# Group 1's first normalisation moved into group 0's routing stage, with an early x load into the arena, and expert-row gathers released by a new index semaphore

A Trainium2 kernel in raw Bass, reviewed for correctness before it was run.

## The reference

~~~python
import jax
import jax.numpy as jnp
from jax import lax
import numpy as np
D_MODEL = 1024
BATCH = 1
SEQ = 1024
DEPTH = 1
DEC_BATCH = 1
DEC_SEQ = 64
PAST_LEN = 1024
CHUNK = 64
N_PAST_CHUNKS = 8
ATTN_REACH = N_PAST_CHUNKS * CHUNK
BAND = (N_PAST_CHUNKS + 1) * CHUNK
N_HEADS_A = 8
HEAD_DIM_A = 64
D_ATTN = N_HEADS_A * HEAD_DIM_A
REL_CLIP = 256
N_REL = 2 * REL_CLIP + 1
ATTN_SCALE = HEAD_DIM_A ** -0.5
N_HEADS_B = 4
DK_B = 128
DV_B = 128
D_RNN = N_HEADS_B * DK_B
IN_WIDTHS = (D_ATTN, D_ATTN, D_ATTN, D_RNN, D_RNN, D_RNN, D_RNN, D_MODEL, D_MODEL)
D_IN = sum(IN_WIDTHS)
IN_SPLITS = tuple(sum(IN_WIDTHS[:i + 1]) for i in range(len(IN_WIDTHS) - 1))
PEER_HEADS = 8
N_KEYS = 128
N_EXPERTS = N_KEYS * N_KEYS
PEER_HALF = 128
PEER_TOPK = 16
PEER_BLOCK = 128
EPS = 1e-6
kernel_name = 'streaming_hybrid_bandattn_hgrn2_peer'
def rmsnorm(x, gain):
    xf = x.astype(jnp.float32)
    y = xf * lax.rsqrt(jnp.mean(xf * xf, axis=-1, keepdims=True) + EPS)
    return (y * gain.astype(jnp.float32)).astype(x.dtype)
def mixer_proj(x, norm_g, w_in, lb):
    b, t, _ = x.shape
    z = rmsnorm(x, norm_g) @ w_in
    q_a, k_a, v_a, f_b, i_b, q_b, g_b, gate_a, gate_b = jnp.split(z, IN_SPLITS, axis=-1)
    def heads_a(a):
        return a.reshape(b, t, N_HEADS_A, HEAD_DIM_A)
    def heads_b(a):
        return a.reshape(b, t, N_HEADS_B, -1).transpose(0, 2, 1, 3).astype(jnp.float32)
    lbh = lb.reshape(N_HEADS_B, 1, DK_B)
    fg = lbh + (1.0 - lbh) * jax.nn.sigmoid(heads_b(f_b))
    logf = jnp.log(fg)
    k_b = 1.0 - fg
    qb = jax.nn.silu(heads_b(q_b))
    vb = heads_b(i_b)
    return heads_a(q_a), heads_a(k_a), heads_a(v_a), qb, k_b, vb, logf, g_b, gate_a, gate_b
def band_attention_prompt(q, k, v, rel_bias):
    b, s, h, d = q.shape
    nc = s // CHUNK
    qc = q.reshape(b, nc, CHUNK, h, d)
    pad = ((0, 0), (ATTN_REACH, 0), (0, 0), (0, 0))
    kc = jnp.pad(k, pad).reshape(b, nc + N_PAST_CHUNKS, CHUNK, h, d)
    vc = jnp.pad(v, pad).reshape(b, nc + N_PAST_CHUNKS, CHUNK, h, d)
    kb = jnp.concatenate([kc[:, i:i + nc] for i in range(N_PAST_CHUNKS + 1)], axis=2)
    vb = jnp.concatenate([vc[:, i:i + nc] for i in range(N_PAST_CHUNKS + 1)], axis=2)
    t_idx = jnp.arange(CHUNK)[:, None]
    j_idx = jnp.arange(BAND)[None, :]
    dist = ATTN_REACH + t_idx - j_idx
    bias = rel_bias[:, jnp.clip(dist, -REL_CLIP, REL_CLIP) + REL_CLIP].astype(jnp.float32)
    key_pos = (jnp.arange(nc)[:, None] - N_PAST_CHUNKS) * CHUNK + j_idx
    scores = jnp.einsum('bnthd,bnjhd->bnhtj', qc, kb).astype(jnp.float32) * ATTN_SCALE + bias
    scores = jnp.where((key_pos >= 0)[None, :, None, None, :], scores, -jnp.inf)
    p = jax.nn.softmax(scores, axis=-1).astype(v.dtype)
    return jnp.einsum('bnhtj,bnjhd->bnthd', p, vb).reshape(b, s, h, d)
def band_attention_step(q, k_new, v_new, k_cache, v_cache, rel_bias):
    past = k_cache.shape[1]
    t = q.shape[1]
    keys = jnp.concatenate([k_cache.astype(k_new.dtype), k_new], axis=1)
    vals = jnp.concatenate([v_cache.astype(v_new.dtype), v_new], axis=1)
    dist = past + jnp.arange(t)[:, None] - jnp.arange(past + t)[None, :]
    bias = rel_bias[:, jnp.clip(dist, -REL_CLIP, REL_CLIP) + REL_CLIP].astype(jnp.float32)
    scores = jnp.einsum('bthd,bjhd->bhtj', q, keys).astype(jnp.float32) * ATTN_SCALE + bias
    p = jax.nn.softmax(scores, axis=-1).astype(vals.dtype)
    return jnp.einsum('bhtj,bjhd->bthd', p, vals)
def hgrn2_chunk(s0, q, k, v, logf):
    t = q.shape[2]
    cum = jnp.cumsum(logf, axis=2)
    causal = jnp.arange(t)[:, None] >= jnp.arange(t)[None, :]
    decay = jnp.exp(jnp.where(causal[..., None], cum[:, :, :, None, :] - cum[:, :, None, :, :], -jnp.inf))
    attn = jnp.einsum('bhtk,bhsk,bhtsk->bhts', q, k, decay)
    o = jnp.einsum('bhtk,bhkv->bhtv', q * jnp.exp(cum), s0) + jnp.einsum('bhts,bhsv->bhtv', attn, v)
    last = cum[:, :, -1:, :]
    s_new = jnp.exp(last[:, :, 0, :])[..., None] * s0 + jnp.einsum('bhsk,bhsv->bhkv', k * jnp.exp(last - cum), v)
    return s_new, o
def hgrn2_prompt(q, k, v, logf):
    b, h, s, _ = q.shape
    nc = s // CHUNK
    def to_chunks(a):
        return a.reshape(b, h, nc, CHUNK, a.shape[-1]).transpose(2, 0, 1, 3, 4)
    s0 = jnp.zeros((b, h, DK_B, DV_B), jnp.float32)
    def step(state, inp):
        return hgrn2_chunk(state, *inp)
    s_fin, o = lax.scan(step, s0, (to_chunks(q), to_chunks(k), to_chunks(v), to_chunks(logf)))
    return s_fin, o.transpose(1, 2, 0, 3, 4).reshape(b, h, s, DV_B)
def peer(x, w_query, sub_keys, u_tab, v_tab):
    shp = x.shape
    xt = x.reshape(-1, D_MODEL)
    n = xt.shape[0]
    q = (xt @ w_query).reshape(n, PEER_HEADS, 2, PEER_HALF)
    s = jnp.einsum('nhpd,phkd->nhpk', q, sub_keys).astype(jnp.float32)
    sv, si = lax.top_k(s, PEER_TOPK)
    comb = (sv[:, :, 0, :, None] + sv[:, :, 1, None, :]).reshape(n, PEER_HEADS, PEER_TOPK * PEER_TOPK)
    cv, ci = lax.top_k(comb, PEER_TOPK)
    i1 = jnp.take_along_axis(si[:, :, 0], ci // PEER_TOPK, axis=-1)
    i2 = jnp.take_along_axis(si[:, :, 1], ci % PEER_TOPK, axis=-1)
    idx = i1 * N_KEYS + i2
    gate = jax.nn.softmax(cv, axis=-1)
    pad = (-n) % PEER_BLOCK
    nb = (n + pad) // PEER_BLOCK
    xt_p = jnp.pad(xt, ((0, pad), (0, 0))).reshape(nb, PEER_BLOCK, D_MODEL)
    idx_p = jnp.pad(idx, ((0, pad), (0, 0), (0, 0))).reshape(nb, PEER_BLOCK, PEER_HEADS, PEER_TOPK)
    gate_p = jnp.pad(gate, ((0, pad), (0, 0), (0, 0))).reshape(nb, PEER_BLOCK, PEER_HEADS, PEER_TOPK)
    def block(args):
        xb, ib, gb = args
        hid = jax.nn.gelu(jnp.einsum('nd,nhkd->nhk', xb, u_tab[ib]).astype(jnp.float32), approximate=False)
        return jnp.einsum('nhk,nhkd->nd', (gb * hid).astype(v_tab.dtype), v_tab[ib])
    out = lax.map(block, (xt_p, idx_p, gate_p))
    return out.reshape(-1, D_MODEL)[:n].reshape(shp).astype(x.dtype)
def finish_layer(x, o_a, o_b, g_b, gate_a, gate_b, hgrn_g, w_a, w_b, w_out,
                 norm_ffn, w_query, sub_keys, u_tab, v_tab):
    b, t, _ = x.shape
    oa = o_a.reshape(b, t, D_ATTN)
    ob = o_b.transpose(0, 2, 1, 3)
    ob = ob * lax.rsqrt(jnp.mean(ob * ob, axis=-1, keepdims=True) + EPS) * hgrn_g.astype(jnp.float32)
    ob = ob * jax.nn.silu(g_b.reshape(b, t, N_HEADS_B, DV_B).astype(jnp.float32))
    ob = ob.reshape(b, t, D_RNN).astype(x.dtype)
    merged = jax.nn.sigmoid(gate_a) * (oa @ w_a) + jax.nn.sigmoid(gate_b) * (ob @ w_b)
    h = x + merged @ w_out
    return h + peer(rmsnorm(h, norm_ffn), w_query, sub_keys, u_tab, v_tab)
def setup_inputs(seed: int = 0) -> dict:
    key = jax.random.key(seed)
    ks = jax.random.split(key, 20)
    def nrm(k, shape, scale):
        return jax.random.normal(k, shape, jnp.float32) * scale
    a_len = min(ATTN_REACH, PAST_LEN)
    return {
        'x_prompt': nrm(ks[0], (BATCH, SEQ, D_MODEL), 1.0),
        'x_sample': nrm(ks[1], (DEC_BATCH, DEC_SEQ, D_MODEL), 1.0),
        'cache_attn_k': nrm(ks[2], (DEPTH, DEC_BATCH, a_len, N_HEADS_A, HEAD_DIM_A), 1.0),
        'cache_attn_v': nrm(ks[3], (DEPTH, DEC_BATCH, a_len, N_HEADS_A, HEAD_DIM_A), 1.0),
        'state_hgrn': nrm(ks[4], (DEPTH, DEC_BATCH, N_HEADS_B, DK_B, DV_B), 0.5),
        'norm_mix': 1.0 + nrm(ks[5], (DEPTH, D_MODEL), 0.05),
        'w_in': nrm(ks[6], (DEPTH, D_MODEL, D_IN), D_MODEL ** -0.5),
        'rel_bias': nrm(ks[7], (DEPTH, N_HEADS_A, N_REL), 0.2),
        'lb_logits': nrm(ks[8], (DEPTH + 1, D_RNN), 0.1),
        'hgrn_norm': 1.0 + nrm(ks[9], (DEPTH, N_HEADS_B, DV_B), 0.05),
        'w_branch_a': nrm(ks[10], (DEPTH, D_ATTN, D_MODEL), D_ATTN ** -0.5),
        'w_branch_b': nrm(ks[11], (DEPTH, D_RNN, D_MODEL), D_RNN ** -0.5),
        'w_out': nrm(ks[12], (DEPTH, D_MODEL, D_MODEL), D_MODEL ** -0.5),
        'norm_ffn': 1.0 + nrm(ks[13], (DEPTH, D_MODEL), 0.05),
        'peer_query': nrm(ks[14], (DEPTH, D_MODEL, PEER_HEADS * 2 * PEER_HALF), D_MODEL ** -0.5),
        'peer_subkeys': nrm(ks[15], (DEPTH, 2, PEER_HEADS, N_KEYS, PEER_HALF), PEER_HALF ** -0.5),
        'peer_u': nrm(ks[16], (DEPTH, N_EXPERTS, D_MODEL), D_MODEL ** -0.5),
        'peer_v': nrm(ks[17], (DEPTH, N_EXPERTS, D_MODEL), PEER_HEADS ** -0.5),
        'norm_final': 1.0 + nrm(ks[18], (D_MODEL,), 0.05),
    }
def reference(x_prompt, x_sample, cache_attn_k, cache_attn_v, state_hgrn, norm_mix, w_in, rel_bias,
              lb_logits, hgrn_norm, w_branch_a, w_branch_b, w_out, norm_ffn, peer_query, peer_subkeys,
              peer_u, peer_v, norm_final):
    lb_all = jnp.cumsum(jax.nn.softmax(lb_logits.astype(jnp.float32), axis=0), axis=0)
    xp = x_prompt
    xs = x_sample
    keep = min(ATTN_REACH, x_prompt.shape[1])
    kp_rows, vp_rows, sp_states = [], [], []
    ks_rows, vs_rows, ss_states = [], [], []
    for l in range(DEPTH):
        lb = lb_all[l]
        qa, ka, va, qb, kb, vb, logf, gb, ga_gate, gb_gate = mixer_proj(xp, norm_mix[l], w_in[l], lb)
        oa = band_attention_prompt(qa, ka, va, rel_bias[l])
        s_fin, ob = hgrn2_prompt(qb, kb, vb, logf)
        kp_rows.append(ka[:, ka.shape[1] - keep:])
        vp_rows.append(va[:, va.shape[1] - keep:])
        sp_states.append(s_fin.astype(x_prompt.dtype))
        xp = finish_layer(xp, oa, ob, gb, ga_gate, gb_gate, hgrn_norm[l], w_branch_a[l], w_branch_b[l],
                          w_out[l], norm_ffn[l], peer_query[l], peer_subkeys[l], peer_u[l], peer_v[l])
        qa, ka, va, qb, kb, vb, logf, gb, ga_gate, gb_gate = mixer_proj(xs, norm_mix[l], w_in[l], lb)
        oa = band_attention_step(qa, ka, va, cache_attn_k[l], cache_attn_v[l], rel_bias[l])
        s_new, ob = hgrn2_chunk(state_hgrn[l].astype(jnp.float32), qb, kb, vb, logf)
        ks_rows.append(ka)
        vs_rows.append(va)
        ss_states.append(s_new.astype(x_sample.dtype))
        xs = finish_layer(xs, oa, ob, gb, ga_gate, gb_gate, hgrn_norm[l], w_branch_a[l], w_branch_b[l],
                          w_out[l], norm_ffn[l], peer_query[l], peer_subkeys[l], peer_u[l], peer_v[l])
    y_prompt = rmsnorm(xp, norm_final)
    y_sample = rmsnorm(xs, norm_final)
    new_k_prompt = jnp.stack(kp_rows, axis=0)
    new_v_prompt = jnp.stack(vp_rows, axis=0)
    new_state_prompt = jnp.stack(sp_states, axis=0)
    new_k_sample = jnp.stack(ks_rows, axis=0)
    new_v_sample = jnp.stack(vs_rows, axis=0)
    new_state_sample = jnp.stack(ss_states, axis=0)
    return (y_prompt, y_sample, new_k_prompt, new_v_prompt, new_state_prompt, new_k_sample, new_v_sample, new_state_sample)
_drawn_inputs = setup_inputs
def setup_inputs(seed=0):
    import zlib
    import numpy as np
    out = dict(_drawn_inputs(seed))
    spreads = {}
    factors = {'rel_bias': 3.104}
    for name, (base, spread) in spreads.items():
        noise = np.random.default_rng([zlib.crc32(name.encode()), seed]).standard_normal(out[name].shape)
        drawn = base * np.exp(spread * noise) if base else spread * noise
        out[name] = jnp.asarray(drawn.astype(out[name].dtype))
    for name, factor in factors.items():
        out[name] = (out[name] * factor).astype(out[name].dtype)
    return out
~~~

## The kernel before

This version passed the check below.

Parts that the change does not touch are left out, as marked.

~~~python
from contextlib import ExitStack
import concourse.bass as bass
from concourse import mybir
F32 = mybir.dt.float32
U32 = mybir.dt.uint32
ALU = mybir.AluOpType
ACT = mybir.ActivationFunctionType
AX = mybir.AxisListType.X
P = 128
D = 1024
DK = D // P
SEQ = 1024
DEC = 64
CH = 64
HA = 8
DA = 512
CB = DA // P
HB = 4
EPS = 1e-6
NREL = 513
CLIP = 256
REACH = 512
WIN = 640
NEAR = 384
SCALE = 64 ** -0.5
NEG = -1e30
LOWEST = -3.0e38
NEXP = 16384
PH = 8
TOPK = 16
NL = 6
LEVELS = [32, 16, 8, 4, 2, 1]
SAMPLE = 8
GROUPS = [[(0, 128, 0)], [(1, 128, 0), (2, 128, 128)], [(3, 128, 0), (4, 128, 128)],
          [(5, 128, 0), (6, 128, 128)], [(SAMPLE, 64, 0), (7, 128, 64)]]
NG = len(GROUPS)
NT = sum(len(g) for g in GROUPS)
WG = 256
MOST = max(len(g) for g in GROUPS)
SG = [g for g in range(NG) if any(t[0] == SAMPLE for t in GROUPS[g])][0]
KV = 6
NW = 3
NWE = 6
R = 15
ND = 6
LISTS = 3
ALL_ON_PE = "IF"
NONE_ON_PE = "BDEGH"
LEAD = 16
HELD = 11
# ... lines 51 to 54 left out
TILES = [t for g in GROUPS for t in g]
HEAD = [(tn, h) for tn, t in enumerate(TILES) for h in range(heads_in(t[0]))]
FIRST = [HEAD.index((tn, 0)) for tn in range(NT)]
HEADS = len(HEAD)
# ... lines 59 to 149 left out
ON_PE = split_rows()
# ... lines 151 to 177 left out
SLOT, TURN, PREV = slot_table()
# ... lines 179 to 245 left out
def build(nc, x_prompt, x_sample, cache_k, cache_v, state_in, norm_mix, w_in, rel_bias, lb_logits,
# ... lines 247 to 281 left out
    h_scr = nc.dram_tensor("h_scr", (SEQ + DEC, D), F32, kind="Internal").ap()
    rel_line = nc.dram_tensor("rel_line", (HA, 768), F32, kind="Internal").ap()
    rel_scr = nc.dram_tensor("rel_scr", (HA, P, NEAR), F32, kind="Internal").ap()
    sk_scr = nc.dram_tensor("sk_scr", (P, 16 * P), F32, kind="Internal").ap()
    xn_scr = nc.dram_tensor("xn_scr", (SEQ + DEC, D), F32, kind="Internal").ap()
    def rows_of(ap_prompt, ap_sample, tid):
        return ap_sample if tid == SAMPLE else ap_prompt[tid * P:(tid + 1) * P, :]
    with ExitStack() as ctx:
        def sb(name, shape, dt=F32):
            return ctx.enter_context(nc.sbuf_tensor(name, shape, dt))
        def sem(name):
            return ctx.enter_context(nc.semaphore(name))
        PS = ctx.enter_context(nc.psum_tensor("PS", [P, 8, 512], F32))
# ... lines 295 to 340 left out
        M = cut(arena[:, 0:8 * WG], DK, WG)
        Q = cut(arena[:, 8 * WG:12 * WG], CB, WG)
        K2 = cut(arena[:, 12 * WG:16 * WG], CB, WG)
        Q2 = cut(arena[:, 16 * WG:20 * WG], CB, WG)
        kC = cut(arena[:, 0:2048], CB, 4 * P)
        vC = cut(arena[:, 12 * WG:12 * WG + 2048], 4, DA)
        kS = part(2624, CB, DEC)
        vS = part(2880, DA)
        hx = part(2 * D, 2, D)
        xn = part(4 * D, 2, D)
        gain_ffn = part(6 * D, D)
        kc = part(0, 4, DA)
        bias = part(6144, 2, WIN)
        gain_hgrn = part(5120, DA)
        sc = part(0, 2, WIN)
        pt = part(2 * WIN, 2, WIN)
        nmax = part(4 * WIN, 4)
        rsum = part(4 * WIN + 4, 4)
        rinv = part(4 * WIN + 8, 4)
        sg = part(0, DK, WG)
        E = part(0, NL + 1, HB, P)
        Lq = part(3584, NL, P)
        Lk = part(4352, NL, P)
        Am = part(5120, NL + 1, P)
        L2 = cut(ring[:, HELD:HELD + 2, :].rearrange("p a b -> p (a b)")[:, 0:2 * NL * P], 2, NL, P)
        attnT = part(6016, 2, P)
        ecum = part(6272, HB, P)
        kdT = part(6784, P)
        ob = part(6912, HB, P)
        ssq = part(7424, HB)
        rsq = part(7428, HB)
        elast = part(7432, HB, 2)
        junk = part(7440, P)
        qp = part(0, 2 * PH, WG)
        s1 = part(5120, 2, 2, P)
        def top_buffers(at):
# ... lines 377 to 408 left out
        merged = sem("merged")
        w_in_sem = [sem(f"w_landed{n}") for n in range(NWE)]
        pj_ready = sem("pj_ready")
        pj_free = [sem("pj_free0"), sem("pj_free1")]
        x_in, n_sq, n_ms, n_rt, n_rs, xn_ready, tr_ready = [sem(n) for n in (
            "x_in", "n_sq", "n_ms", "n_rt", "n_rs", "xn_ready", "tr_ready")]
        tr_free = sem("tr_free")
        kc_in, vc_in, kt_tr, kt_cp, kv_out = [sem(n) for n in ("kc_in", "vc_in", "kt_tr", "kt_cp", "kv_out")]
        bias_in = [sem("bias_in0"), sem("bias_in1")]
        at_sc, at_biased, at_max, at_exp, at_pT, at_ptc, at_pv, at_rinv, at_oa = [sem(n) for n in (
            "at_sc", "at_biased", "at_max", "at_exp", "at_pT", "at_ptc", "at_pv", "at_rinv", "at_oa")]
        oT_tr, oT_cp = sem("oT_tr"), sem("oT_cp")
        f_fg, f_ln = sem("f_fg"), sem("f_ln")
        hg_am = sem("hg_am")
        hg_D, hg_E, hg_kq, hg_L, hg_at, hg_red, hg_kdT, hg_kdc, hg_st, hg_S, hg_o, hg_oc, hg_ms, hg_rt, hg_ob, \
            hg_oT, hg_obc, st_out = [sem(n) for n in (
                "hg_D", "hg_E", "hg_kq", "hg_L", "hg_at", "hg_red", "hg_kdT", "hg_kdc", "hg_st", "hg_S", "hg_o",
                "hg_oc", "hg_ms", "hg_rt", "hg_ob", "hg_oT", "hg_obc", "st_out")]
        h_out = sem("h_out")
        skT_in, tk_sc, tk_cp, tk_done, tk_cv, tk_exp = [sem(n) for n in (
            "skT_in", "tk_sc", "tk_cp", "tk_done", "tk_cv", "tk_exp")]
        gain_in, gf_in, rel_mid, gh_in, acc_clear, folded = [sem(n) for n in (
            "gain_in", "gf_in", "rel_mid", "gh_in", "acc_clear", "folded")]
        xt_in = [sem("xt_in0"), sem("xt_in1")]
        xp_made = sem("xp_made")
        row_in = [sem(f"row_in{r}") for r in range(R)]
        dve_used, pe_used = sem("dve_used"), sem("pe_used")
        diag_made, v_added = sem("diag_made"), sem("v_added")
        e_gelu, e_w, e_sq, e_ms, e_rt, e_y, y_out, e_rs = [sem(n) for n in (
            "e_gelu", "e_w", "e_sq", "e_ms", "e_rt", "e_y", "y_out", "e_rs")]
        block = ctx.enter_context(nc.Block())
        def n_tr(g, s, ti):
# ... lines 441 to 448 left out
        def gate_product(g, s, c):
            return [n for n in by_stage[g, s] if products[n][4] == "gate" and (products[n][5] - 28) % 8 == c][0]
        def place(n, W=WG):
            _, _, t, kind, _, _, i = products[n]
            bank = PS[:, 2 * sets[t][1] + i, :]
# ... lines 454 to 462 left out
        s_slot = (tile_ids[stn + 1] + 1) % 2
        via_acc = [kept(g, ti) for g in range(NG) for ti in range(len(GROUPS[g]))]
        xt_landed = [sum(48 if tile_ids[t] == SAMPLE else 0 if via_acc[t] else 32 for t in range(tn % 2, tn + 1, 2))
                     for tn in range(NT)]
        def list_at(q):
            tn, h = HEAD[q]
            return tn % LISTS * P + h * TOPK
        tile_at = [(g, ti) for g in range(NG) for ti in range(len(GROUPS[g]))]
        xn_done = [norm_no[g, "H", ti] + 1 for g, ti in tile_at]
        k_tiles = {g: [ti for ti, (tid, _, _) in enumerate(GROUPS[g]) if tid >= 4] for g in range(NG)}
        kt_before = {g: sum(len(k_tiles[q]) for q in range(g)) for g in range(NG + 1)}
        x_tiles, loads = {}, 0
        for g in range(NG):
            loads += len(GROUPS[g])
            x_tiles[g, "A"] = 16 * loads
            loads += len(GROUPS[g]) - (1 if g < 2 else 0)
            x_tiles[g, "H"] = 16 * loads
        h_landed = [32 * through(g) for g in range(NG + 1)]
        def x_of(g, s, ti):
            if kept(g, ti) and g < 2 or s == "H+" and kept(g, ti):
                return acc[:, tiles_to(g) % 2, :]
            return hx[:, ti, :]
        def xn_of(g, s, ti):
            return xt[:, :] if s == "H" and kept(g, ti) else xn[:, ti, :]
        @block.sync
        def _(sp):
            for ti, (tid, rows, _) in enumerate(GROUPS[0]):
                sp.dma_start(x_of(0, "A", ti)[0:rows], rows_of(xp, xs, tid)).then_inc(x_in, 16)
            def load_weights(b):
                w, k0, c0 = blocks[b]
                if block_before[b] is not None:
                    sp.wait_ge(pj_ready, last_product[block_before[b]] + 1)
# ... lines 495 to 507 left out
        def _(pool):
            pool.memset(ident, 0.0).then_inc(consts, 1)
            pool.wait_ge(consts, 1)
            pool.affine_select(out=ident, in_=ident, compare_op=ALU.not_equal, fill=1.0, base=0,
                               pattern=[[-1, P]], channel_multiplier=1).then_inc(consts, 1)
            pool.iota(iota16[:, :], pattern=[[1, TOPK]], base=0, channel_multiplier=0,
                      allow_small_or_imprecise_dtypes=True).then_inc(consts, 1)
            pool.memset(masks[:, 0:NL, :], 0.0).then_inc(consts, 1)
            pool.wait_ge(consts, 4)
            for lev, s in enumerate(LEVELS):
                pool.memset(masks[:, lev, :].rearrange("p (b t s) -> p b t s", t=2, s=s)[:, :, 1, :], 1.0)\
                    .then_inc(consts, 1)
            pool.wait_ge(relE, 1)
            pool.dma_start(rel_line[:, 0:767], rel[:, 0:767]).then_inc(rel_mid, 16)
            pool.wait_ge(rel_mid, 16)
            pool.dma_start(rel_scr, bass.AP(rel_line.tensor, 127 + WIN - NEAR, [[768, HA], [-1, P], [1, NEAR]])).then_inc(rel_out, 16)
            pool.wait_ge(consts, 10)
            for lev, s in enumerate(LEVELS):
                m = masks[:, lev, :].rearrange("p (b w) -> p b w", w=2 * s)
                nb = P // (2 * s)
                pool.affine_select(out=m, in_=m, compare_op=ALU.is_ge, fill=0.0, base=0,
                                   pattern=[[-2 * s, nb], [0, 2 * s]], channel_multiplier=1).then_inc(consts, 1)
            pool.wait_ge(consts, 16)
            for lev, s in enumerate(LEVELS):
                m = masks[:, lev, :].rearrange("p (b w) -> p b w", w=2 * s)
# ... lines 533 to 535 left out
            def load_tile(tn):
                g, ti = tile_at[tn]
                tid, rows, _ = GROUPS[g][ti]
                if via_acc[tn]:
                    return
                pool.wait_ge(h_out, h_landed[g + 1])
                if tn >= 1:
                    pool.wait_ge(xp_made, 2 * tn)
                if tn >= 2:
                    pool.wait_ge(e_sq, tn - 1)
                    pool.wait_ge(y_out, 16 * (tn - 1))
                pool.dma_start(xt[0:rows, :], xn_scr[tid * P:tid * P + rows, :]).then_inc(xt_in[tn % 2], 16)
                if tid == SAMPLE:
                    pool.dma_start(xt[DEC:P, :], xn_scr[tid * P:tid * P + rows, :]).then_inc(xt_in[tn % 2], 16)
                    pool.memset(acc[DEC:P, tn % 2, :], 0.0).then_inc(acc_clear, 1)
                pool.dma_start(acc[0:rows, tn % 2, :], h_scr[tid * P:tid * P + rows, :]).then_inc(xt_in[tn % 2], 16)
            for n, (m, kind, q, k) in enumerate(rows_in):
                tn, h = HEAD[q]
                g, ti = tile_at[tn]
                if kind == "u" and k == 0:
                    if h == 0:
                        load_tile(tn)
                    pool.wait_ge(tk_done, top_no[g, ti, h] + 1)
                if PREV[n] is not None:
                    _, who, seq = taken[rows_in[PREV[n]][1:]]
                    pool.wait_ge(dve_used if who == "dve" else pe_used, seq + 1)
                at = list_at(q) + k
                pool.indirect_dma_start(
                    ring[:, SLOT[n], :], None, u_tab if kind == "u" else v_tab,
                    bass.IndirectOffsetOnAxis(ap=idx[:, at:at + 1], axis=0)).then_inc(row_in[SLOT[n]], 16)
        @block.tensor
        def _(pe):
            def product(n, j, u, done, act_in):
                g, _, t, kind, _, _, i = products[n]
                mine, pair, base, first, _ = sets[t]
# ... lines 571 to 577 left out
                for k in range(4):
                    kk = 4 * j + k
                    if kind == "fm":
                        W = width(g)
# ... lines 582 to 589 left out
            def turn_rows(g, s, ti):
                tid, rows, c0 = GROUPS[g][ti]
                pe.wait_ge(xn_ready, norm_no[g, s, ti] + 1)
                for half in range(2):
                    m = n_tr(g, s, ti) + half
# ... lines 595 to 602 left out
            def mix(g):
                tiles = GROUPS[g]
                nt = len(tiles)
                W = width(g)
                for _ in range(6):
                    yield
                for ti in range(nt):
                    turn_rows(g, "A", ti)
                    yield
                pe.wait_ge(tr_free, n_tr(g, "A", nt - 1) + 2)
                for n, j, u, done in parts[g, "B"]:
                    product(n, j, u, done, xnT)
# ... lines 615 to 701 left out
                yield
                pe.wait_ge(oT_cp, tile_no[g, nt - 1] + 1)
                for n, j, u, done in parts[g, "D"]:
                    product(n, j, u, done, Q if products[n][4] == "branch" else xnT)
# ... lines 706 to 793 left out
                for n, j, u, done in parts[g, "G"]:
                    if products[n][4] == "branch":
                        pe.wait_ge(hg_obc, tile_no[g, nt - 1] + 1)
                    product(n, j, u, done, Q2 if products[n][4] == "branch" else xnT)
                    yield
# ... lines 799 to 805 left out
                for ti in range(nt):
                    turn_rows(g, "H", ti)
                    yield
                pe.wait_ge(tr_free, n_tr(g, "H", nt - 1) + 2)
                pe.wait_ge(skT_in, 16 * (g + 1))
                turns = [(ti, h) for ti in range(nt) for h in range(heads_in(tiles[ti][0]))]
# ... lines 812 to 879 left out
        def _(act):
# ... lines 881 to 884 left out
            act.wait_ge(consts, 2)
            def load_x(g, s):
                for ti, (tid, rows, _) in enumerate(GROUPS[g]):
                    if s == "A" or g >= 2 or not kept(g, ti):
                        act.dma_start(x_of(g, s, ti)[0:rows], rows_of(xp, xs, tid)).then_inc(x_in, 16)
            def load_bias(g, h):
                bh = g * HA + h
                if bh >= 2:
                    q = att_no[((bh - 2) // HA, (bh - 2) % HA, len(GROUPS[(bh - 2) // HA]) - 1)]
                    act.wait_ge(at_biased, q + 1)
                for t0 in (0, 64):
                    j0 = WIN - NEAR + t0
                    act.dma_start(bias[t0:t0 + 64, bh % 2, j0:j0 + 320], rel_scr[h, t0:t0 + 64, t0:t0 + 320])\
                       .then_inc(bias_in[bh % 2], 16)
            def norm_squares(g, s):
                for ti, (tid, rows, c0) in enumerate(GROUPS[g]):
                    act.activation(xn[0:rows, ti, :], x_of(g, s, ti)[0:rows], ACT.Square,
                                   accum_out=ss[0:rows, ti:ti + 1]).then_inc(n_sq, 1)
            def norm_root(g, s):
                act.wait_ge(n_ms, norm_batch[g, s] + 1)
                act.activation(rstd[:, 0:len(GROUPS[g])], ss[:, 0:len(GROUPS[g])], ACT.Sqrt).then_inc(n_rt, 1)
            def sigmoid_gates(g, s, W):
                for n, _, _, done in parts[g, s]:
                    if done and products[n][4] == "gate":
                        act.wait_ge(pj_ready, n + 1)
                        c = (products[n][5] - 28) % 8
                        act.activation(sg[:, c:c + 2, 0:W], place(n, W), ACT.Sigmoid)\
                           .then_inc(free_sem(n), 1)
                    yield
                yield
            def mix(g):
                tiles = GROUPS[g]
                nt = len(tiles)
                W = width(g)
                yield
                if g > 1:
                    act.wait_ge(tk_done, top_no[g, 0, 0])
                if g > 0:
                    load_bias(g, 0)
                    load_bias(g, 1)
                if g == 1:
                    act.dma_start(gain_f[:, :], bass.AP(norm_final.tensor, 0, [[0, P], [1, D]])).then_inc(gf_in, 16)
                if g == SG:
                    act.dma_start(kc, cache_k[0, 0].rearrange("(t p) h d -> p t (h d)", p=P)).then_inc(kc_in, 16)
                    act.dma_start(vC, cache_v[0, 0].rearrange("(t p) h d -> p t (h d)", p=P)).then_inc(vc_in, 16)
                    act.dma_start(S_tile[:, :, s_slot, :], state_in[0, 0].rearrange("h k v -> k h v"))\
                       .then_inc(state_loaded, 16)
                if g == 0:
                    act.wait_ge(ss_set, 1)
                act.wait_ge(x_in, x_tiles[g, "A"])
                norm_squares(g, "A")
                yield
                yield
                norm_root(g, "A")
                yield
                yield
                act.wait_ge(n_rs, g + 1)
                for ti, (tid, rows, c0) in enumerate(tiles):
                    act.activation(xn[0:rows, ti, :], x_of(g, "A", ti)[0:rows], ACT.Copy, scale=rstd[0:rows, ti:ti + 1])\
                       .then_inc(xn_ready, 1)
                yield
                if g == 0:
                    act.wait_ge(const_in, 16)
                for ti, (tid, rows, c0) in enumerate(tiles):
                    for half in range(2):
                        m = n_tr(g, "A", ti) + half
                        act.wait_ge(tr_ready, m + 1)
                        for k in range(4):
                            kk = 4 * half + k
                            i = act.activation(xnT[:, kk, c0:c0 + rows], PS[:, m % 4, k * P:k * P + rows], ACT.Copy,
                                               scale=gain_mix[:, kk:kk + 1])
                        i.then_inc(tr_free, 1)
                    yield
# ... lines 958 to 982 left out
                for i_, ti in enumerate(k_tiles[g]):
                    tid, rows, _ = tiles[ti]
                    act.wait_ge(kt_tr, kt + i_ + 1)
                    act.activation(T2[0:rows, ti, :], PS[0:rows, i_, :], ACT.Copy).then_inc(kt_cp, 1)
                if g == SG:
                    for t in range(4):
                        i_ = len(k_tiles[g]) + t
                        act.wait_ge(kt_tr, kt + i_ + 1)
                        act.activation(kC[:, :, t * P:(t + 1) * P],
                                       PS[:, i_ % 4, :].rearrange("p (c t) -> p c t", c=CB), ACT.Copy)\
# ... lines 993 to 1029 left out
                def scaled(step):
# ... lines 1031 to 1035 left out
                    act.activation(T1[0:rows, ti, h * 64:(h + 1) * 64], PS[0:rows, 3, 256:320], ACT.Copy,
                                   scale=rinv[0:rows, i % 4:i % 4 + 1]).then_inc(at_oa, 1)
                steps = [s for s in att if s[0] == g]
                n = len(steps)
# ... lines 1040 to 1094 left out
                for ti, (tid, rows, c0) in enumerate(tiles):
# ... lines 1096 to 1103 left out
                    def keys_turned(h):
                        fh = ft * HB + h
                        act.wait_ge(hg_kdT, fh + 1)
                        if fh >= 1:
                            act.wait_ge(hg_st, fh)
                        act.activation(kdT[0:rows, :], PS[0:rows, 3, 0:P], ACT.Copy).then_inc(hg_kdc, 1)
                    def outputs(h):
                        fh = ft * HB + h
# ... lines 1112 to 1119 left out
                    for h in range(HB):
# ... lines 1121 to 1123 left out
                        if g == 0:
                            act.wait_ge(sk_tr, h + 1)
                            act.activation(skTs[:, 4 * h:4 * h + 4, :], PS[:, 6 + h % 2, :].rearrange("p (a b) -> p a b", a=4),
                                           ACT.Copy).then_inc(sk_cp, 1)
                        yield
                        yield
# ... lines 1130 to 1165 left out
                for ti, (tid, rows, c0) in enumerate(tiles):
# ... lines 1167 to 1172 left out
                    if not kept(g, ti):
                        act.dma_start(h_scr[tid * P:tid * P + rows, :], hx[0:rows, ti, :]).then_inc(h_out, 16)
                        act.dma_start(xn_scr[tid * P:tid * P + rows, :], xn[0:rows, ti, :]).then_inc(h_out, 16)
                    yield
                turns = [(ti, h) for ti in range(nt) for h in range(heads_in(tiles[ti][0]))]
                both = 2 if tiles[0][0] == SAMPLE else 1
                qn = by_stage[g, "I"]
                def copy_queries(a, b):
                    for n in qn[2 * a:2 * b]:
                        act.wait_ge(pj_ready, n + 1)
                        c = products[n][5]
                        act.activation(qp[:, c:c + 2, 0:W], place(n, W), ACT.Copy).then_inc(free_sem(n), 1)
                def copy_scores(i):
                    ti, h = turns[i]
                    o = top_no[g, ti, h]
                    act.wait_ge(tk_sc, o + 1)
                    if o >= tops:
                        act.wait_ge(tk_done, o - 1)
                    act.activation(scores_of(o), PS[:, 2 + o % 2, 0:2 * P].rearrange("p (a b) -> p a b", a=2), ACT.Copy)\
                       .then_inc(tk_cp, 1)
                act.wait_ge(h_out, h_landed[g + 1])
                copy_queries(0, both)
                copy_scores(0)
                yield
                for i in range(len(turns)):
                    o = top_no[g, turns[i][0], turns[i][1]]
                    more = both * i // 2, both * (i + 1) // 2
                    if g:
                        for _ in range(4):
                            yield
                    copy_queries(both + more[0], both + more[1])
                    if g:
                        top_weights(o)
                        yield
                    if i + 1 < len(turns):
                        copy_scores(i + 1)
                        if i + 2 == len(turns) and g + 1 < NG:
                            load_x(g + 1, "A")
                    if g or i + 1 < len(turns):
                        yield
            def top_weights(o):
                _, _, _, _, _, _, cv, _, _, ge, gsum, _, ncv, _, _, _ = top_of(o)
                act.wait_ge(tk_cv, o + 1)
                act.activation(ge, cv, ACT.Exp, bias=ncv, accum_out=gsum).then_inc(tk_exp, 1)
            def make_diag(q, k):
                rows = tile_rows[HEAD[q][0]]
                seq = taken["v", q, k][2]
                if k == ON_PE[q][0]:
                    act.wait_ge(e_w, q + 1)
                if seq >= ND:
                    act.wait_ge(pe_used, seq - ND + 1)
                act.activation(diag[:, seq % ND, 0:rows], sel[:, :] if rows == DEC else ident, ACT.Copy,
                               scale=wk[:, q % 2, k:k + 1]).then_inc(diag_made, 1)
            def unit(kind, m, k):
                if kind == "R":
                    if m < HEADS and k == 0 and HEAD[m][1] == 0:
                        tn = HEAD[m][0]
                        if via_acc[tn]:
                            act.wait_ge(xn_ready, xn_done[tn])
                        else:
                            act.wait_ge(xt_in[tn % 2], xt_landed[tn])
# ... lines 1234 to 1261 left out
        def _(dve):
# ... lines 1263 to 1272 left out
            def route(o, tn, h):
# ... lines 1274 to 1302 left out
                link_top(i)
                dve.tensor_scalar(ncv[r], cv[r, 0:1], -1.0, None, ALU.mult)
                link_top(dve.max(cv[r, 8:16], comb2[r]))
                link_top(dve.max_index(ci[r, 8:16], cv[r, 8:16], comb2[r]))
                dve.tensor_scalar(ab[r, 0, :], ci[r], 4, None, ALU.logical_shift_right).then_inc(tk_cv, 1)
                i = dve.tensor_scalar(ab[r, 1, :], ci[r], 15, None, ALU.bitwise_and)
                yield
                link_top(i)
                link_top(dve.tensor_copy(abf[r], ab[r]))
                square = [rows, 2, TOPK, TOPK]
                i = dve.tensor_tensor(eq[r], abf[r].unsqueeze(3).to_broadcast(square),
                                      iota16[r, :].unsqueeze(1).unsqueeze(1).to_broadcast(square), ALU.is_equal)
                yield
                link_top(i)
                link_top(dve.tensor_tensor(eq[r], eq[r], sif[r].unsqueeze(2).to_broadcast(square), ALU.mult))
                link_top(dve.tensor_reduce(i12[r], eq[r], AX, ALU.add))
                at = tn % LISTS * P + h * TOPK
                dve.scalar_tensor_tensor(out=idx[r, at:at + TOPK], in0=i12[r, 0, :], scalar=128.0, in1=i12[r, 1, :],
                                         op0=ALU.mult, op1=ALU.add)
                dve.wait_ge(tk_exp, o + 1)
                link_top(dve.reciprocal(ginv[r], gsum[r]))
                dve.tensor_scalar(gates[r, at:at + TOPK], ge[r], ginv[r], None, ALU.mult).then_inc(tk_done, 1)
                yield
            dve.memset(S_tile[:, :, 0, :], 0.0)
            dve.memset(ss[:, :], 1.0).then_inc(ss_set, 1)
            dve.memset(hid[:, :, :], 0.0)
            dve.memset(restart[:, :], 1.0).then_inc(dve_chain, 1)
            chain[0] += 1
            dve.wait_ge(dve_chain, chain[0])
            link(dve.memset(restart[:, :].rearrange("p (c t) -> p c t", t=CH)[:, :, 0:1], 0.0))
            dve.wait_ge(rel_in, 16)
            dve.tensor_tensor(rel[:, 383:767], rel_raw[:, NREL - 1:NREL - 385:-1],
                              rel_raw[:, NREL - 1:NREL].to_broadcast([HA, 384]), ALU.subtract)
            dve.memset(rel[:, 0:383], 0.0).then_inc(relE, 1)
            dve.wait_ge(consts, 2)
            link(dve.tensor_tensor(sel[:, :], ident[:, 0:DEC], ident[:, DEC:P], ALU.add))
            def norm_mean(g, s):
                nt = len(GROUPS[g])
                dve.wait_ge(n_sq, norm_no[g, s, nt - 1] + 1)
                dve.tensor_scalar(ss[:, 0:nt], ss[:, 0:nt], 1.0 / D, EPS, ALU.mult, ALU.add).then_inc(n_ms, 1)
            def gated(g, stage, W):
                late = []
                def gate(n):
                    c = products[n][5]
                    dve.wait_ge(pj_ready, n + 1)
                    gn = gate_product(g, stage, c)
                    dve.wait_ge(*freed(gn))
                    if stage == "D":
                        dve.tensor_tensor(M[:, c:c + 2, 0:W], place(n, W), sg[:, c:c + 2, 0:W], ALU.mult)\
                           .then_inc(free_sem(n), 1)
                    else:
                        dve.tensor_tensor(sg[:, c:c + 2, 0:W], place(n, W), sg[:, c:c + 2, 0:W], ALU.mult)\
                           .then_inc(free_sem(n), 1)
                        dve.wait_ge(*freed(n))
# ... lines 1357 to 1363 left out
                    gate(q)
                yield
            def mix(g):
                tiles = GROUPS[g]
                W = width(g)
                nt = len(tiles)
                yield
                yield
                dve.memset(bias[0:DEC, :, 576:WIN], NEG)
                dve.memset(bias[DEC:P, :, 0:DEC], NEG)
                dve.memset(bias[0:DEC, :, 0:WIN - NEAR], 0.0)
                link(dve.memset(bias[DEC:P, :, DEC:WIN - NEAR + DEC], 0.0))
                norm_mean(g, "A")
                yield
                yield
                dve.wait_ge(n_rt, norm_batch[g, "A"] + 1)
                dve.reciprocal(rstd[:, 0:nt], rstd[:, 0:nt]).then_inc(n_rs, 1)
                yield
                yield
                for ti in range(nt):
                    yield
                for _ in range(16 + 2 * nt):
                    yield
                yield
                def bias_max(step):
                    i = att_no[step]
                    _, h, ti = step
                    rows, w = geometry(g, ti)
                    bh = g * HA + h
# ... lines 1393 to 1406 left out
                def inverse_sum(step):
# ... lines 1408 to 1411 left out
                    if i >= 4:
                        dve.wait_ge(at_oa, i - 3)
                    dve.reciprocal(rinv[0:rows, i % 4:i % 4 + 1], rsum[0:rows, i % 4:i % 4 + 1]).then_inc(at_rinv, 1)
                steps = [s for s in att if s[0] == g]
                n = len(steps)
# ... lines 1417 to 1506 left out
                for ti, (tid, rows, c0) in enumerate(tiles):
# ... lines 1508 to 1554 left out
                    dve.wait_ge(hg_oc, HB * ft + HB)
                    dve.tensor_scalar(ssq[0:rows, :], ssq[0:rows, :], 1.0 / P, EPS, ALU.mult, ALU.add).then_inc(hg_ms, 1)
                    yield
                    dve.wait_ge(hg_rt, ft + 1)
# ... lines 1559 to 1561 left out
                    dve.tensor_tensor(ob[0:rows].rearrange("p h d -> p (h d)"), ob[0:rows].rearrange("p h d -> p (h d)"),
                                      T2[0:rows, ti, :], ALU.mult).then_inc(hg_ob, 1)
                    yield
                    yield
                yield from gated(g, "G", W)
                dve.wait_ge(x_in, x_tiles[g, "H"])
                T = tiles_to(g)
                if kept(g, 0) and T >= 2:
# ... lines 1570 to 1590 left out
                dve.wait_ge(gain_in, 16 * (g + 1))
                dve.wait_ge(n_rt, norm_batch[g, "H"] + 1)
                link(dve.reciprocal(rstd[:, 0:nt], rstd[:, 0:nt]))
                if kept(g, 0) and T >= 1:
                    dve.wait_ge(xp_made, 2 * T)
                if kept(g, 0) and T >= 2:
                    dve.wait_ge(e_sq, T - 1)
                for ti, (tid, rows, c0) in enumerate(tiles):
                    dve.scalar_tensor_tensor(out=xn_of(g, "H", ti)[0:rows], in0=x_of(g, "H+", ti)[0:rows],
                                             scalar=rstd[0:rows, ti:ti + 1],
                                             in1=gain_ffn[0:rows, :], op0=ALU.mult, op1=ALU.mult).then_inc(xn_ready, 1)
                yield
                for ti in range(nt):
                    yield
                yield
                if g == 0:
                    for _ in range(tops - 1):
                        yield
                    return
                for ti, (tid, rows, c0) in enumerate(tiles):
                    for h in range(heads_in(tid)):
                        yield from route(top_no[g, ti, h], tile_no[g, ti], h)
            latest = [0]
            routes = [route(q, 0, q) for q in range(tops)]
            def unit(kind, m, k):
                if kind == "T":
                    next(routes[m])
                elif kind == "W":
                    at = list_at(m)
                    dve.wait_ge(e_gelu, m + 1)
                    if m >= 2:
                        dve.wait_ge(diag_made, made_to[m - 2])
                    dve.tensor_tensor(wk[:, m % 2, :], glu[:, m % 2, :], gates[:, at:at + TOPK], ALU.mult).then_inc(e_w, 1)
                elif kind == "R":
                    if m < HEADS:
# ... lines 1626 to 1628 left out
                        if k == 0:
                            if via_acc[tn]:
                                dve.wait_ge(xn_ready, xn_done[tn])
                            else:
                                dve.wait_ge(xt_in[s], xt_landed[tn])
# ... lines 1634 to 1640 left out
                    if m >= 2 and k not in ON_PE[m - 2]:
# ... lines 1642 to 1649 left out
                        dve.scalar_tensor_tensor(out=acc[:, s, :], in0=ring[:, SLOT[n], :],
                                                 scalar=wk[:, q % 2, k:k + 1], in1=acc[:, s, :],
                                                 op0=ALU.mult, op1=ALU.add).then_inc(dve_used, 1)
                        latest[0] = seq + 1
                elif kind == "S":
# ... lines 1655 to 1665 left out
                elif kind == "F":
# ... lines 1667 to 1672 left out
                    elif step == 2:
                        dve.wait_ge(e_rt, tn + 1)
                        dve.reciprocal(erstd[0:rows, s:s + 1], erstd[0:rows, s:s + 1]).then_inc(e_rs, 1)
                        dve.wait_ge(e_rs, tn + 1)
                        dve.wait_ge(gf_in, 16)
                        dve.scalar_tensor_tensor(out=acc[0:rows, s, :], in0=acc[0:rows, s, :], scalar=erstd[0:rows, s:s + 1],
                                                 in1=gain_f[0:rows, :], op0=ALU.mult, op1=ALU.mult).then_inc(e_y, 1)
            interleave(mix, unit)
_INS = ["x_prompt", "x_sample", "cache_attn_k", "cache_attn_v", "state_hgrn", "norm_mix", "w_in", "rel_bias",
        "lb_logits", "hgrn_norm", "w_branch_a", "w_branch_b", "w_out", "norm_ffn", "peer_query", "peer_subkeys",
        "peer_u", "peer_v", "norm_final"]
_FLAT = {"peer_u": 1, "peer_v": 1}
_OUTS = [(1, SEQ, D), (1, DEC, D), (1, 1, 512, HA, 64), (1, 1, 512, HA, 64), (1, 1, HB, P, P),
         (1, 1, DEC, HA, 64), (1, 1, DEC, HA, 64), (1, 1, HB, P, P)]
def kernel(**inputs):
# ... lines 1688 to 1693 left out
    for name in _INS:
# ... lines 1695 to 1698 left out
        args.append(nc.dram_tensor(f"in_{name}", a.shape, _mybir.dt.from_np(a.dtype), kind="ExternalInput").ap())
    for i, shape in enumerate(_OUTS):
        args.append(nc.dram_tensor(f"out_{i}", shape, _mybir.dt.float32, kind="ExternalOutput").ap())
# ... lines 1702 to 1706 left out
~~~

## The change

The change hides the start of group 1 behind the routing stage of group 0. The x rows of group 1 are loaded at the start of that stage, the second tile into `x_ahead`, a part of the arena unused at that point. The squares, mean, root, inverse and scaling are then spread over the steps in which ACT and DVE have little to do. Separately, the gathers of expert rows now wait for `tk_idx`, raised when the index list is written, so they no longer wait for the softmax gates behind `tk_done`.

~~~diff
--- before.py
+++ after.py
@@ -357,8 +357,9 @@
         nmax = part(4 * WIN, 4)
         rsum = part(4 * WIN + 4, 4)
         rinv = part(4 * WIN + 8, 4)
         sg = part(0, DK, WG)
+        x_ahead = arena[:, 12 * WG:12 * WG + D]
         E = part(0, NL + 1, HB, P)
         Lq = part(3584, NL, P)
         Lk = part(4352, NL, P)
         Am = part(5120, NL + 1, P)
@@ -424,8 +425,9 @@
             hg_oT, hg_obc, st_out = [sem(n) for n in (
                 "hg_D", "hg_E", "hg_kq", "hg_L", "hg_at", "hg_red", "hg_kdT", "hg_kdc", "hg_st", "hg_S", "hg_o",
                 "hg_oc", "hg_ms", "hg_rt", "hg_ob", "hg_oT", "hg_obc", "st_out")]
         h_out = sem("h_out")
+        tk_idx = sem("tk_idx")
         skT_in, tk_sc, tk_cp, tk_done, tk_cv, tk_exp = [sem(n) for n in (
             "skT_in", "tk_sc", "tk_cp", "tk_done", "tk_cv", "tk_exp")]
         gain_in, gf_in, rel_mid, gh_in, acc_clear, folded = [sem(n) for n in (
             "gain_in", "gf_in", "rel_mid", "gh_in", "acc_clear", "folded")]
@@ -478,8 +480,10 @@
             loads += len(GROUPS[g]) - (1 if g < 2 else 0)
             x_tiles[g, "H"] = 16 * loads
         h_landed = [32 * through(g) for g in range(NG + 1)]
         def x_of(g, s, ti):
+            if g == 1 and ti == 1 and s == "A":
+                return x_ahead
             if kept(g, ti) and g < 2 or s == "H+" and kept(g, ti):
                 return acc[:, tiles_to(g) % 2, :]
             return hx[:, ti, :]
         def xn_of(g, s, ti):
@@ -554,9 +558,9 @@
                 g, ti = tile_at[tn]
                 if kind == "u" and k == 0:
                     if h == 0:
                         load_tile(tn)
-                    pool.wait_ge(tk_done, top_no[g, ti, h] + 1)
+                    pool.wait_ge(tk_idx, top_no[g, ti, h] + 1)
                 if PREV[n] is not None:
                     _, who, seq = taken[rows_in[PREV[n]][1:]]
                     pool.wait_ge(dve_used if who == "dve" else pe_used, seq + 1)
                 at = list_at(q) + k
@@ -902,8 +906,13 @@
                                    accum_out=ss[0:rows, ti:ti + 1]).then_inc(n_sq, 1)
             def norm_root(g, s):
                 act.wait_ge(n_ms, norm_batch[g, s] + 1)
                 act.activation(rstd[:, 0:len(GROUPS[g])], ss[:, 0:len(GROUPS[g])], ACT.Sqrt).then_inc(n_rt, 1)
+            def normalised(g):
+                act.wait_ge(n_rs, g + 1)
+                for ti, (tid, rows, c0) in enumerate(GROUPS[g]):
+                    act.activation(xn[0:rows, ti, :], x_of(g, "A", ti)[0:rows], ACT.Copy, scale=rstd[0:rows, ti:ti + 1])\
+                       .then_inc(xn_ready, 1)
             def sigmoid_gates(g, s, W):
                 for n, _, _, done in parts[g, s]:
                     if done and products[n][4] == "gate":
                         act.wait_ge(pj_ready, n + 1)
@@ -930,19 +939,19 @@
                     act.dma_start(S_tile[:, :, s_slot, :], state_in[0, 0].rearrange("h k v -> k h v"))\
                        .then_inc(state_loaded, 16)
                 if g == 0:
                     act.wait_ge(ss_set, 1)
-                act.wait_ge(x_in, x_tiles[g, "A"])
-                norm_squares(g, "A")
-                yield
-                yield
-                norm_root(g, "A")
-                yield
-                yield
-                act.wait_ge(n_rs, g + 1)
-                for ti, (tid, rows, c0) in enumerate(tiles):
-                    act.activation(xn[0:rows, ti, :], x_of(g, "A", ti)[0:rows], ACT.Copy, scale=rstd[0:rows, ti:ti + 1])\
-                       .then_inc(xn_ready, 1)
+                if g != 1:
+                    act.wait_ge(x_in, x_tiles[g, "A"])
+                    norm_squares(g, "A")
+                yield
+                yield
+                if g != 1:
+                    norm_root(g, "A")
+                yield
+                yield
+                if g != 1:
+                    normalised(g)
                 yield
                 if g == 0:
                     act.wait_ge(const_in, 16)
                 for ti, (tid, rows, c0) in enumerate(tiles):
@@ -1190,8 +1199,10 @@
                         act.wait_ge(tk_done, o - 1)
                     act.activation(scores_of(o), PS[:, 2 + o % 2, 0:2 * P].rearrange("p (a b) -> p a b", a=2), ACT.Copy)\
                        .then_inc(tk_cp, 1)
                 act.wait_ge(h_out, h_landed[g + 1])
+                if g == 0:
+                    load_x(1, "A")
                 copy_queries(0, both)
                 copy_scores(0)
                 yield
                 for i in range(len(turns)):
@@ -1205,10 +1216,17 @@
                         top_weights(o)
                         yield
                     if i + 1 < len(turns):
                         copy_scores(i + 1)
-                        if i + 2 == len(turns) and g + 1 < NG:
+                        if i + 2 == len(turns) and 0 < g < NG - 1:
                             load_x(g + 1, "A")
+                    if g == 0 and i == 2:
+                        act.wait_ge(x_in, x_tiles[1, "A"])
+                        norm_squares(1, "A")
+                    if g == 0 and i == 3:
+                        norm_root(1, "A")
+                    if g == 0 and i == 5:
+                        normalised(1)
                     if g or i + 1 < len(turns):
                         yield
             def top_weights(o):
                 _, _, _, _, _, _, cv, _, _, ge, gsum, _, ncv, _, _, _ = top_of(o)
@@ -1317,9 +1335,9 @@
                 link_top(dve.tensor_tensor(eq[r], eq[r], sif[r].unsqueeze(2).to_broadcast(square), ALU.mult))
                 link_top(dve.tensor_reduce(i12[r], eq[r], AX, ALU.add))
                 at = tn % LISTS * P + h * TOPK
                 dve.scalar_tensor_tensor(out=idx[r, at:at + TOPK], in0=i12[r, 0, :], scalar=128.0, in1=i12[r, 1, :],
-                                         op0=ALU.mult, op1=ALU.add)
+                                         op0=ALU.mult, op1=ALU.add).then_inc(tk_idx, 1)
                 dve.wait_ge(tk_exp, o + 1)
                 link_top(dve.reciprocal(ginv[r], gsum[r]))
                 dve.tensor_scalar(gates[r, at:at + TOPK], ge[r], ginv[r], None, ALU.mult).then_inc(tk_done, 1)
                 yield
@@ -1339,8 +1357,12 @@
             def norm_mean(g, s):
                 nt = len(GROUPS[g])
                 dve.wait_ge(n_sq, norm_no[g, s, nt - 1] + 1)
                 dve.tensor_scalar(ss[:, 0:nt], ss[:, 0:nt], 1.0 / D, EPS, ALU.mult, ALU.add).then_inc(n_ms, 1)
+            def norm_inverse(g):
+                nt = len(GROUPS[g])
+                dve.wait_ge(n_rt, norm_batch[g, "A"] + 1)
+                dve.reciprocal(rstd[:, 0:nt], rstd[:, 0:nt]).then_inc(n_rs, 1)
             def gated(g, stage, W):
                 late = []
                 def gate(n):
                     c = products[n][5]
@@ -1372,13 +1394,14 @@
                 dve.memset(bias[0:DEC, :, 576:WIN], NEG)
                 dve.memset(bias[DEC:P, :, 0:DEC], NEG)
                 dve.memset(bias[0:DEC, :, 0:WIN - NEAR], 0.0)
                 link(dve.memset(bias[DEC:P, :, DEC:WIN - NEAR + DEC], 0.0))
-                norm_mean(g, "A")
-                yield
-                yield
-                dve.wait_ge(n_rt, norm_batch[g, "A"] + 1)
-                dve.reciprocal(rstd[:, 0:nt], rstd[:, 0:nt]).then_inc(n_rs, 1)
+                if g != 1:
+                    norm_mean(g, "A")
+                yield
+                yield
+                if g != 1:
+                    norm_inverse(g)
                 yield
                 yield
                 for ti in range(nt):
                     yield
@@ -1603,9 +1626,13 @@
                 for ti in range(nt):
                     yield
                 yield
                 if g == 0:
-                    for _ in range(tops - 1):
+                    for i_ in range(tops - 1):
+                        if i_ == 3:
+                            norm_mean(1, "A")
+                        if i_ == 4:
+                            norm_inverse(1)
                         yield
                     return
                 for ti, (tid, rows, c0) in enumerate(tiles):
                     for h in range(heads_in(tid)):
~~~

## The check

The check is the build for the chip, then a run in the instruction-level simulator with its race detector on. The run must end, and the outputs must be finite and agree with the reference within bounds. The ways it can end:

A. it passes
B. a data race: two accesses to the same memory (SBUF, PSUM or DRAM) that nothing orders, a PSUM bank conflict among them
C. a semaphore race: a wait that different increments can meet, or an increment or clear that is not ordered with a wait and can change what the wait sees
D. deadlock or hang: instructions wait on each other for ever, whether the build finds the cycle, the simulator stops, or the run times out
E. NaN or inf turns up in an output or on the way
F. wrong values: finite, but they differ from the reference by more than the check allows
G. a read of memory that was never written or still holds another tile's data, or an access out of bounds
H. the build refuses the kernel: no space, an operand or instruction that the hardware rules do not allow, or a check of the builder such as low-precision accumulation
I. the chip stops the program with an error

## The review, before the run

**x_ahead.** `arena[:, 12*WG:12*WG + D]` is columns 3072 to 4096, exactly K2. The old home, `hx[:, 1, :]`, is scratch 3072..4096 and lies under `qp` (0..4096), so a new place was needed.
- The writer is the ACT DMA in `load_x(1, "A")`. By then ACT has passed `n_ms` of the H norm, which DVE raises after group 0's HGRN work. It has also taken PE's H transposes, so the old K2 readers are done.
- The readers are `norm_squares(1, "A")`, behind `act.wait_ge(x_in, x_tiles[1, "A"])`, and `normalised(1)`.
- Group 1 can refill K2 only from products that need xnT, hence `xn_ready`.
- `vC` shares these columns only in group 4.
- The homes of `skT` and of the early routing buffers are not shown.

**acc slot 1.** `x_of(1, "A", 0)` is `acc[:, 1, :]`, loaded earlier than before. Tile 0 uses slot 0, so nothing visible conflicts.

**xn written during routing.** xn is scratch 4096..6144, and `s1` is 5120..5632.
- Group 0's heads have o < `tops` and skip the `tk_done` wait in `copy_scores`, so they should not share the two `s1` buffers.
- The old `mix(1)` also wrote xn with no wait on `tk_done`, which implies that the early buffers lie elsewhere.
- Tile 0 is kept, so its H rows go to `xt`, and no `xn_scr` store reads xn.
- After `normalised(1)`, the bias loads go to a buffer that starts at 6144, past the end of xn.

**Counts.**
- `x_in`: 16 after A0, 16 for H0, 48 for A1, 64 for H1, all unchanged.
- `n_sq`, `n_ms` and `n_rt` still run A0, H0, A1, and `n_rs` reaches 2 for A1.
- `xn_ready`: 1 for A0, 2 for H0, 3 and 4 for A1. The H0 increment precedes A1's because the scores copied before it depend on it.

**Deadlock.** Yield counts are unchanged on both engines. After the first scores, ACT squares fall in step i=2 and DVE `norm_mean` in step 3. ACT `norm_root` is also in step 3, DVE `norm_inverse` in step 4 and ACT `normalised` in step 5. Every wait points to an earlier step, or to DVE work in the same step that does not need ACT's later work. Removing the norm from `mix(1)` keeps its yields, and `0 < g < NG - 1` avoids a second load.

**ss and rstd.** Squares overwrite `ss` after ACT's own H root. `norm_root` overwrites `rstd` after A1's `n_ms`, which follows DVE's last H use.

**tk_idx.** There is one increment per route, in `top_no` order, on the instruction that writes idx. Pool waits for the same number as before.
- The gates write is no longer ordered before the gather. W(m) reads gates after `e_gelu`. That depends on DVE's u-row work, which must follow route(m)'s end in DVE program order or the old version would have hung. In-order DVE completion closes it; the existing `ncv` write already relies on such cover through `tk_cv`.
- L2 occupies ring slots 11 and 12. Their HGRN use ends before the group's routes, so `tk_idx` orders that too.
- idx reuse across three lists does not rest on `tk_done` at the gather.

**Least trusted.** Ring slots from HELD up deserve the least trust. If group 0's early `cv`, `ge` or `gsum` lived there and the slots opened with head 7, `tk_idx` at 8 alone would not hold a gather until ACT's exp is done with them. `tk_done` at 8 would. If the slots open with tile 1, `tk_idx` at 9 implies that route 7 has finished. The allocation is in omitted lines, so this remains the main doubt, along with `skT` sharing K2.

**Numerics and shapes.** The arithmetic is unchanged, group 1's tiles are full 128 rows, and x_ahead is [128, 1024].

Chances: A 0.65, B 0.18, C 0.03, D 0.04, E 0.01, F 0.04, G 0.02, H 0.02, I 0.01

Forecast: A

## The result

The version failed with a data race.

~~~text
PsumBankConflict: PSUM bank conflict (core 0): PE WRITE(PS) and the earlier Activation READ(PS) both use PSUM bank 3, partitions 0-31, and nothing orders them: the earlier instruction is Activation instruction #130 and engine PE is only synchronized with Activation instructions through #129. Two engines may not access one 2048-byte PSUM bank within the same 32-partition quadrant at the same time, reads included and whether or not their bytes overlap (here partitions 0-127 on Activation and 0-127 on PE): the bank is one single-ported RAM per partition and the hardware does not arbitrate. On trn2 the NEFF runs to completion and NRT reports TRAINIUM_NC_ERROR_TYPE_PSUM_COLLISION (NRT_EXEC_COMPLETED_WITH_ERR, code 1004), a colliding read can return corrupted data and a colliding Activation or DVE write is mostly dropped; measured for every pairing of a PE write, an Activation read or write and a DVE read or write in one block, clean across quadrants and across banks. Order the two with a semaphore wait, or put them on different banks. (neuron-cc's scheduler fences such pairs, in a pass concourse does not run; Tile serializes the accesses to each PSUM bank.)
Prior Instruction I-18174 : ACT Activation wait:S[tk_sc]>=8 out=[dt.float32@ring_set+13056:[[15360, 128], [1, 256]]] in=[dt.float32@PS_set+1536:[[4096, 128], [1, 256]], 0, 1, 0] func=ActivationFunctionType.Copy  update:S[tk_cp]++1
Current Instruction I-10069 :  PE Matmult wait:S[tr_free]>=4 out=[dt.float32@PS_set+1536:[[4096, 128], [1, 128]]] in=[dt.float32@masks_set+768:[[896, 128], [1, 128]], dt.float32@arena_set+10752:[[12800, 128], [1, 128]]] start_tensor_calc=True stop_tensor_calc=True is_transpose=True tile_size=(128, 128) tile_position=(0, 0) 
~~~

## The repair

A later version passed the same check. Against the failing version:

~~~diff
--- before.py
+++ after.py
@@ -587,18 +587,21 @@
                                        start=(kk == 0 and u == 0), stop=(kk == end), skip_group_check=True)
                     else:
                         _, rows, c0 = GROUPS[g][i]
                         mm = pe.matmul(place(n)[0:rows], act_in[:, kk, c0:c0 + rows], w[:, k, :],
                                        start=(kk == 0), stop=(kk == end), skip_group_check=True)
                 if done:
                     mm.then_inc(pj_ready, 1)
             def turn_rows(g, s, ti):
                 tid, rows, c0 = GROUPS[g][ti]
+                if g == 1 and s == "A":
+                    pe.wait_ge(tk_cp, tops)
+                    pe.wait_ge(*freed(by_stage[0, "I"][-1]))
                 pe.wait_ge(xn_ready, norm_no[g, s, ti] + 1)
                 for half in range(2):
                     m = n_tr(g, s, ti) + half
                     if m >= 4:
                         pe.wait_ge(tr_free, m - 3)
                     for k in range(4):
                         kk = 4 * half + k
                         mm = pe.transpose(PS[:, m % 4, k * P:k * P + rows], xn_of(g, s, ti)[0:rows, kk * P:(kk + 1) * P],
                                           ident[0:rows, 0:rows])
~~~

## Why

**What used to order the two engines.** PSUM bank 3 has two users here. ACT's `copy_scores` reads `PS[:, 2 + o % 2, 0:2 * P]`, so odd `o` means bank 3. PE's `turn_rows` writes transposes into bank `m % 4`. PE starts them after `pe.wait_ge(xn_ready, norm_no[g, s, ti] + 1)`, and from `m >= 4` on after `tr_free >= m - 3`.

In the printed code `tr_free` counts evacuated transposes, and the value that PE waits for says nothing about the copy of head 7. In the version before, the missing order came from ACT's program order. The scaling that raises `xn_ready` for group 1 stood in ACT's `mix(1)`, after every score copy of group 0. A PE that had seen those increments knew that the copies were done.

**What the change did.** It calls `normalised(1)` inside group 0's routing loop, under `if g == 0 and i == 5`. Trip `i` calls `copy_scores(i + 1)` before that point. Heads 0 to 6 are therefore copied before `xn_ready` is raised. Head 7 is copied in trip 6, after it.

**The instructions in the message.** The ACT instruction waits for `tk_sc >= 8`. That wait is `o + 1`, so `o = 7` and the bank is 2 + 7 % 2 = 3. The PE instruction waits for `tr_free >= 4`, so `m = 7` and the bank is 7 % 4 = 3. Each tile uses two values of `m`: group 0 takes 0, 1 (A) and 2, 3 (H), group 1 takes 4, 5 and 6, 7.

The PE operand agrees. Taking scratch to start at 20 * WG = 5120, where Q2 ends, 10752 - 5120 = 5632. Column 5632 of scratch is `xn` tile 1 (5120) plus 4 * 128, the first transpose of the second half of tile 1.

For this `m`, `tr_free >= 4` is already met by group 0's own four turns. `xn_ready` covers ACT up to the scaling of group 1's second tile. Between that scaling and `copy_scores(7)` no other ACT instruction of this routine appears, because the query copies of trip 6 are an empty range. This fits "only synchronized with Activation instructions through #129" against #130.

Bank 2 escapes: `m = 6` meets the copy of head 6, which still precedes `normalised(1)`.

**The repair.** `pe.wait_ge(tk_cp, tops)` removes the fault. The reported ACT copy raises `tk_cp`, one increment per head. `tops` is not printed; group 0's eight routes and the passing run make it 8. The eighth increment is the copy of head 7, so PE cannot write bank 3 until ACT has read it. This is a real order between the two accesses and not a way around the checker. It stands before all of group 1's A transposes, although only `m = 7` needs it.

The second line, `pe.wait_ge(*freed(by_stage[0, "I"][-1]))`, concerns the query copies. With eight query products (16 columns of `qp`, two per product), the last pair is copied by `copy_queries(3, 4)` in trip 5, before `normalised(1)`. On that count it adds no order that `xn_ready` lacks. The product table is not printed and the line was not removed alone (not run).

**What has nothing to do with it.** `x_ahead`, the earlier `load_x(1, "A")`, the moved DVE steps and `tk_idx` all remain in the version that passed. The evidence does not show whether the `tk_cp` wait alone would pass.

## On a chip

It could do harm on a chip: the PSUM page of the Trainium skill says that two engines on one bank and quadrant at once raise a collision error (status 1004), and that the colliding read can return wrong data. By the code, the transpose could also overwrite head 7's scores before ACT copies them, which would give wrong expert choices. Whether the two overlap in time in a given execution is not shown.

## The review in hindsight

The review expected a pass. It stopped too early at "`xn_ready`: 1 for A0, 2 for H0, 3 and 4 for A1." The count is right, but a count does not say which earlier ACT instructions an increment vouches for. The review did not ask whether PE's wait still meant what it had meant when the increment stood after the whole routing loop.

No PSUM bank was traced at all, although the moved increment is PE's licence to write PSUM. The printed code was enough to raise the question, though the `tr_free` wait inside `turn_rows` and the definition of `n_tr` were in lines left out: `PS[:, 2 + o % 2, 0:2 * P]` in `copy_scores`, `PS[:, m % 4, k * P:k * P + rows]` in ACT's evacuation of the transposes, and `copy_scores(i + 1)` against `i == 5`. Head 7 is copied in trip 6, from bank 3, after `normalised(1)`.

The doubts that the review named were about SBUF sharing. "Ring slots from HELD up deserve the least trust" pointed at the wrong memory, and the later passing run, which keeps `tk_idx`, shows no race there. The findings on `x_ahead`, on deadlock and on `tk_idx` agree with that run.

## What to carry to other kernels

When an increment moves earlier in an engine's program, list every instruction of that engine that used to stand before it and now stands after it. For each one, ask whether another engine's wait on that semaphore was the only thing ordering it. Include PSUM banks: a wait that guards an SBUF operand may also be the only order on the bank that the waiter writes next. Checking that counts and values are unchanged does not answer this question.
